# A change to a kernel

A Trainium2 kernel in raw Bass. Each change is traced through the code before it is run; then its result is given, and at the end why.

## The inputs

From the reference program:

~~~python
D_MODEL = 1024
BATCH = 1
SEQ = 512
DEPTH = 2
GRID_W = 64
CTX_LEN = 256
N_BRANCH = 3
MIX_W = 512
HEAD_DIM = 64
N_HEADS = MIX_W // HEAD_DIM
CONV_WIDTH = 3
D_DECAY_LORA = 64
D_AAA_LORA = 64
D_GATE_LORA = 128
NA_ROWS = 8
NA_COLS = 16
D_FF = -(-(8 * D_MODEL) // (3 * 256)) * 256
ROPE_THETA = 10000.0
EPS = 1e-6
LN_X_EPS = 64e-5
NEG_INF = -1e30
C_CONV = 3 * MIX_W
C_RWKV = 3 * MIX_W + D_DECAY_LORA + D_AAA_LORA
C_ATTN = 3 * MIX_W
C_GATE = N_BRANCH * D_MODEL
D_IN = C_CONV + C_RWKV + D_GATE_LORA + C_ATTN + C_GATE
IN_SPLITS = [C_CONV, C_CONV + C_RWKV, C_CONV + C_RWKV + D_GATE_LORA, C_CONV + C_RWKV + D_GATE_LORA + C_ATTN]
RWKV_SPLITS = [MIX_W, 2 * MIX_W, 3 * MIX_W, 3 * MIX_W + D_DECAY_LORA]
kernel_name = 'hybrid_conv_rwkv7_natten_dit'
_drawn_inputs = setup_inputs
def setup_inputs(seed: int = 0) -> dict:
    key = jax.random.key(seed)
    ks = jax.random.split(key, 26)
    f32 = jnp.float32
    def nrm(k, shape, s):
        return s * jax.random.normal(k, shape, f32)
    return {
        'x': nrm(ks[0], (BATCH, SEQ, D_MODEL), 1.0),
        'c': nrm(ks[1], (BATCH, D_MODEL), 1.0),
        'ctx': nrm(ks[2], (BATCH, CTX_LEN, D_MODEL), 1.0),
        'c_ctx': nrm(ks[3], (D_MODEL,), 1.0),
        'w_ada': nrm(ks[4], (DEPTH, D_MODEL, 6 * D_MODEL), D_MODEL ** -0.5),
        'b_ada': nrm(ks[5], (DEPTH, 6 * D_MODEL), 0.01),
        'norm_g': 1.0 + nrm(ks[6], (DEPTH, 4, D_MODEL), 0.05),
        'w_in': nrm(ks[7], (DEPTH, D_MODEL, D_IN), D_MODEL ** -0.5),
        'conv_w': nrm(ks[8], (DEPTH, CONV_WIDTH, MIX_W), CONV_WIDTH ** -0.5),
        'rwkv_mu': jax.random.uniform(ks[9], (DEPTH, 2, C_RWKV), f32, 0.0, 1.0),
        'rwkv_w0': jax.random.uniform(ks[10], (DEPTH, 2, MIX_W), f32, -6.0, 0.0),
        'rwkv_w2': nrm(ks[11], (DEPTH, 2, D_DECAY_LORA, MIX_W), 0.1 * D_DECAY_LORA ** -0.5),
        'rwkv_a0': nrm(ks[12], (DEPTH, 2, MIX_W), 0.1),
        'rwkv_a2': nrm(ks[13], (DEPTH, 2, D_AAA_LORA, MIX_W), 0.5 * D_AAA_LORA ** -0.5),
        'rwkv_kk': 0.85 + nrm(ks[14], (DEPTH, MIX_W), 0.05),
        'rwkv_ka': 1.0 + nrm(ks[15], (DEPTH, MIX_W), 0.05),
        'rwkv_rk': nrm(ks[16], (DEPTH, N_HEADS, HEAD_DIM), 0.1),
        'rwkv_g2': nrm(ks[17], (DEPTH, D_GATE_LORA, MIX_W), D_GATE_LORA ** -0.5),
        'lnx_g': 1.0 + nrm(ks[18], (DEPTH, MIX_W), 0.05),
        'lnx_b': nrm(ks[19], (DEPTH, MIX_W), 0.01),
        'na_rpb': nrm(ks[20], (DEPTH, N_HEADS, 2 * NA_ROWS - 1, 2 * NA_COLS - 1), 0.1),
        'w_up': nrm(ks[21], (DEPTH, N_BRANCH, MIX_W, D_MODEL), MIX_W ** -0.5),
        'w_o': nrm(ks[22], (DEPTH, D_MODEL, D_MODEL), D_MODEL ** -0.5),
        'w_ffn_in': nrm(ks[23], (DEPTH, D_MODEL, 2 * D_FF), D_MODEL ** -0.5),
        'w_ffn_out': nrm(ks[24], (DEPTH, D_FF, D_MODEL), D_FF ** -0.5),
    }
def setup_inputs(seed=0):
    import zlib
    import numpy as np
    out = dict(_drawn_inputs(seed))
    spreads = {}
    factors = {'rwkv_w2': 8.0, 'rwkv_a0': 5.367, 'lnx_g': 6.225, 'lnx_b': 46.086, 'na_rpb': 24.054}
    for name, (base, spread) in spreads.items():
        noise = np.random.default_rng([zlib.crc32(name.encode()), seed]).standard_normal(out[name].shape)
        drawn = base * np.exp(spread * noise) if base else spread * noise
        out[name] = __import__('jax').numpy.asarray(drawn.astype(out[name].dtype))
    for name, factor in factors.items():
        out[name] = (out[name] * factor).astype(out[name].dtype)
    return out
~~~

## The kernel

This version passes the check below. Parts that the changes do not touch are left out, as marked.

~~~python
import math
from contextlib import ExitStack
import numpy as np
import concourse.bass as bass
from concourse import mybir
D, SEQ, CTX, DEPTH, MIX, HD, FF = 1024, 512, 256, 2, 512, 64, 2816
P = 128
T = CTX + SEQ
GW, GR = 64, SEQ // 64
NROW, NCOL = 8, 16
KD, KM, NJ = D // P, MIX // P, FF // P
HP = MIX // P
# ... lines 13 to 66 left out
    def __init__(self, sem, passes=1, per=1, primed=0):
        self.sem, self.passes, self.per, self.primed = sem, passes, per, primed
        self.total = primed + passes * per
    def ready(self, use, i, k=1):
        return i * self.per + (use * self.total + self.primed + k)
    def free(self, use, i, k=1):
        return i * self.per + (use * self.total + k)
def program(nc, a, debug=None):
    F = mybir.dt.float32
    R = mybir.dt.float32r
# ... lines 77 to 80 left out
    with ctx:
        def sb(name, n):
            return ctx.enter_context(nc.sbuf_tensor(name, [P, n], F))
        def sem(name):
            return ctx.enter_context(nc.semaphore(name))
# ... lines 86 to 96 left out
        def both(name, n):
            with nc.sbuf_tensor(name, [P, n], F) as whole:
                pass
            return whole, ctx.enter_context(nc.sbuf_tensor(name + "_rounded", [P, n], R))
        resid, resid_r = both("resid", KD * T)
        hx, hx_r = both("hx", KD * T)
        slots, slots_r = zip(*[both(f"slot{s}", 8 * P) for s in range(4)])
        NA_ = 9216 + 25984
        with nc.sbuf_tensor("arena", [P, NA_], F) as arena:
            pass
        with nc.sbuf_tensor("branches_low", [P, 3 * HP * T], R) as br_lo, nc.sbuf_tensor("branches_high", [P, 3 * HP * T], R) as br_hi:
            pass
        win_hi = ctx.enter_context(nc.sbuf_tensor("branch_weights_high", [P, 3 * 8 * P], R))
        sb("arena_low", NJ * T - 3 * 8 * P)
        hx_hi, hx_lo, w_parts = [ctx.enter_context(nc.sbuf_tensor(name, [P, n], R))
# ... lines 112 to 144 left out
        slab_used = [sem(f"slab_used_{s}") for s in range(4)]
# ... lines 146 to 160 left out
        lora_high = sem("lora_weights_rounded")
# ... lines 162 to 164 left out
        segs_of = lambda l, all_tokens=False: [0, 1] if (l == 0 or all_tokens) else [1]
# ... lines 166 to 172 left out
        def phase_barrier(e, name):
            phase_arrive(e, name)
# ... lines 175 to 181 stand in the diff
            STREAM.append(((l, "ffn_in"), NJ // 2, (1, 1, 1, 1)))
            STREAM.append(((l, "ffn_out"), 2, (1, 5, 5, 0)))
        before, sofar = {}, [0] * 4
        for key, passes, uses in STREAM:
# ... lines 186 to 190 left out
        def wait_slab(pe, l, phase, s, i, k=0):
            pe.wait_ge(slab_full[s], nth(l, phase, s, i, k) * 16 + 16)
        def block(s, j):
            return slots[s][:, j * P:(j + 1) * P]
        def products(outs, blocks, rhs, segs, done_before=None):
# ... lines 196 to 209 left out
        WIN_HI = [win_hi[:, s * 8 * P:(s + 1) * 8 * P] for s in range(3)]
        slab_split = [sem(f"slab_split_{s}") for s in range(2)]
        def hx_product(out, high, low, k, s):
            c0, c1 = SEGS[s]
            w = slice(k * P, (k + 1) * P)
            return split_products(out, high[:, w], low[:, w], MIX_HI[:, k, c0:c1], MIX_LO[:, k, c0:c1], k == 0, k == KD - 1)
        def hx_products(outs, slot, segs, done_before=None):
            for s in segs:
                for k in range(KD):
                    first, last = hx_product(outs[s], WIN_HI[slot], slots_r[slot], k, s)
                    if done_before is not None:
                        first.then_inc(done_before, 1)
                        done_before = None
            return last
        def pair(i, width=(CTX, SEQ)):
            return [bank[i][:, 0:width[0]], bank[i + 1][:, 0:width[1]]]
        def sync_program(sp):
            def load(l, phase, s, i, k, src, cols=8 * P):
                sp.wait_ge(slab_used[s], nth(l, phase, s, i, k) + 1)
# ... lines 229 to 244 stand in the diff
                stage_sp(sp, l, PRO, -1, 0)
                for hp in range(HP - 1):
                    stage_sp(sp, l, BODY, hp, hp + 1)
                stage_sp(sp, l, TAIL, HP - 1, HP)
                tile_load(sp, l, NRW + 3)
# ... lines 250 to 297 left out
            return last
        def add_bias(l, j, n, ps):
# ... lines 300 to 306 stand in the diff
            def rows(j):
                pe.wait_ge(ada_full[j], 16)
                ada_rows(ADA_SLAB[j], bank[2 * (j // 4 % 2)][:, j % 4 * P:(j % 4 + 1) * P])
# ... lines 310 to 357 left out
        def square(act, use, k, src, dst, reuse=True):
# ... lines 359 to 377 left out
        def stats_pe(pe, use, segs, tiles=range(KD)):
# ... lines 379 to 401 left out
        def rest_dve(dve, use, half, k, lo):
# ... lines 403 to 407 left out
            nc.vector.tensor_tensor(rest[:, k, lo:T], WHOLE[half][k % 4][:, lo:T], high[:, k, lo:T], ALU.subtract).then_inc(norm_rest.sem, 1)
# ... lines 409 to 428 left out
        def norm_act(act, use, half, segs):
            for k in range(KD):
# ... lines 431 to 437 left out
                if k % 2 == 0:
                    for s in segs:
# ... lines 440 to 445 stand in the diff
        def add_dve(dve, use, half, segs, Y):
            lo = SEGS[segs[0]][0]
# ... lines 448 to 456 left out
        ZSEG = [(1, 1 + CTX), (2 + CTX, 2 + T)]
        def conv_step(dve, l, i, j):
            def tile(k, s):
                return CT[:, k, SEGS[s][0]:SEGS[s][1]]
# ... lines 461 to 494 left out
        ZR = [rw(T + 3) for _ in range(3)]
        WIDE_AT = rw.at
        wide = rw(10 * W1)
        TMP = [wide[:, i * W1:(i + 1) * W1] for i in range(8)]
# ... lines 499 to 523 left out
        PRO, BODY, TAIL, ATT = "pro", "body", "tail", "attention"
        TILES_IN = {PRO: 11, BODY: 9, TAIL: 6, ATT: 4}
        FIRST_TILE = {(PRO, -1): 0}
# ... lines 527 to 530 left out
        NT = len(TILES)
        NRW = FIRST_TILE[ATT, 0]
# ... lines 533 to 544 left out
        def tile_bank(l, g, s):
            if len(tile_segs(l, g)) == 2:
                return s
            return 1 - sum(len(tile_segs(l, y)) == 1 for y in range(g)) % 2
        def tile_out(l, g, s):
            return bank[6 + tile_bank(l, g, s)][:, 0:SEGS[s][1] - SEGS[s][0]]
# ... lines 551 to 553 left out
        def seg_count(l, g, s):
            return sum(s in tile_segs(x, y) for x in range(l + 1) for y in range(NT if x < l else g + 1))
# ... lines 556 to 582 left out
        rw_tables = sem("rwkv_tables_loaded")
        lora_prod = sem("lora_products")
        lora_copy = sem("lora_copied")
        lora_mix = sem("lora_mixed")
        lora_act = sem("lora_activated")
        w_high = Count(sem("mix_weights_rounded"), NT)
        w_low = Count(sem("mix_weight_rests"), NT)
        seg_prod = [sem(f"tile_products_{s}") for s in range(2)]
        seg_taken = [sem(f"tile_taken_{s}") for s in range(2)]
        spilled = [Count(sem(f"tile_in_dram_{b}"), (spill_no(NRW - 1) + 3 - b) // 3, 16) for b in range(3)]
        att_spilled = [Count(sem(f"attention_tile_in_dram_{b}"), (NT - NRW) // 2, 16) for b in range(2)]
# ... lines 594 to 612 left out
        def weights_high(g):
            return WIN_HI[g % 3] if g < NRW + 3 else WIN_ATT[g % 2]
        class Banks:
            def __init__(self, pe):
                self.pe, self.busy, self.slot_before = pe, [None, None], None
            def free(self, s):
                if self.busy[s] is not None:
                    self.pe.wait_ge(*self.busy[s])
        def tile_steps(pe, l, g, segs, banks_of, mark, rows_due):
            slot = g % 3
            for s in segs:
                for k in range(KD):
                    if k == 0:
                        pe.wait_ge(w_low.sem, w_low.ready(l, g))
                        banks_of.free(tile_bank(l, g, s))
                    first, last = hx_product(tile_out(l, g, s), weights_high(g), slots_r[slot], k, s)
                    if banks_of.slot_before is not None:
                        first.then_inc(slab_used[banks_of.slot_before], 1)
                        banks_of.slot_before = None
                    if k == KD - 1:
                        last.then_inc(seg_prod[s], 1)
# ... lines 634 to 651 left out
        def tile_load(sp, l, g):
            s = g % 3
            sp.wait_ge(slab_used[s], nth(l, "rwkv", s, 0, g // 3) + 1)
            sp.dma_start(slots[s][:, :], a["w_mix"][l, g]).then_inc(slab_full[s], 16)
        def rows_load(sp, c):
            if c < 2:
                sp.wait_ge(slab_used[3], nth(0, "rwkv", 3, 0, 0) + 1)
# ... lines 659 to 661 left out
        def tile_round(act, l, g):
            wait_slab(act, l, "rwkv", g % 3, 0, g // 3)
            nc.scalar.activation(weights_high(g), slots[g % 3][:, :], ACT.Copy).then_inc(w_high.sem, 1)
        def tile_rest(pool, l, g):
            pool.wait_ge(w_high.sem, w_high.ready(l, g))
            for half in (slice(0, 4 * P), slice(4 * P, 8 * P)):
                last = nc.gpsimd.tensor_tensor(slots_r[g % 3][:, half], slots[g % 3][:, half], weights_high(g)[:, half], ALU.subtract)
            last.then_inc(w_low.sem, 1)
# ... lines 670 to 692 stand in the diff
            for s in range(2):
                nc.scalar.activation(ZL[:, ZSEG[s][0]:ZSEG[s][1]], pair(0)[s], ACT.Copy)
            act.drain().then_inc(lora_copy, 1)
# ... lines 696 to 701 stand in the diff
            last.then_inc(lora_act, 1)
        def lora_dve(dve, l):
            for z in [ZL] + ZR:
# ... lines 705 to 727 left out
        def stage_pe(pe, l, st, hp, hq):
            stage = 0 if st == PRO else hp + 1
            at_bank = Banks(pe)
            g0 = FIRST_TILE[st, hp]
            where = [0]
            def mark(name):
                gap_of[l, st, hp, name] = where[0]
            outs = [1, 0] if l == 0 else [1]
            both_done = 2 // len(outs)
            def small(name, s, lhs, rhs, done, taken_by, count=1):
                at_bank.free(s)
                nc.tensor.matmul(pair(6)[s], lhs, rhs, start=True, stop=True).then_inc(done.sem, count)
# ... lines 740 to 742 left out
            def tile(t, part=None):
                g = g0 + t
                segs = [s for s in tile_order(g) if s in tile_segs(l, g) and part in (None, s)]
                def rows_due(k):
                    for c in rows_of(l, g)[(k == 6):(k == 6) + 1] if k in (3, 6) else []:
                        rows_pe(pe, c, at_bank)
                        mark(("rows", c))
                        yield 0.5
                yield from tile_steps(pe, l, g, segs, at_bank, mark, rows_due)
# ... lines 752 to 757 stand in the diff
                    r = slice(64 * x, 64 * x + 64)
                    for s in (1, 0):
# ... lines 760 to 771 left out
            def gate_of_readout():
                for s in outs:
                    yield small("gt", s, SMALL[:, 2 * P:3 * P], SG[:, SEGS[s][0]:SEGS[s][1]], post_pe, (post_act.sem, post_act.ready(l, hp, 2 - s)), both_done)
                nc.tensor.drain().then_inc(small_free.sem, 1)
            def sum_of_readout(j):
                for s in outs:
                    if s == 1:
                        pe.wait_ge(*((post_dve.sem, post_dve.ready(l, hp, 1)) if j == 0 else (post_act.sem, post_act.ready(l, hp, 3))))
                    yield small(("sum", j), s, SAME, TMP[2 * j][:, SEGS[s][0]:SEGS[s][1]], post_pe,
# ... lines 781 to 791 stand in the diff
                    yield from decay_and_rate(1)
                    nc.tensor.drain().then_inc(small_free.sem, 1)
# ... lines 794 to 837 left out
            def weight(t0, t1):
                return sum(KD * sum(COST[s] for s in tile_segs(l, g0 + t)) + 0.5 * len(rows_of(l, g0 + t)) for t in range(t0, t1))
            out_cost = sum(COST[s] for s in outs)
# ... lines 841 to 847 stand in the diff
                spans = [weight(0, 5) / 5] * 5 + [weight(5, 6) + read]
            def fill(b, i, parts):
                where[0] = GAPS * b + i
                filler.upto(sum(spans[:b]) + spans[b] * parts)
# ... lines 852 to 860 left out
            nc.tensor.drain().then_inc(slab_used[at_bank.slot_before], 1)
            for s in range(2):
                at_bank.free(s)
        def blocks_of(st):
            return [st != PRO] * 5 + [st != TAIL]
        def stage_act(act, l, st, hp, hq):
            g0, nt = FIRST_TILE[st, hp], TILES_IN[st]
            at = lambda name: gap_of[l, st, hp, name]
            outs = [1, 0] if l == 0 else [1]
            both_done, lo = 2 // len(outs), SEGS[outs[-1]][0]
            def rounding():
                for g in range(g0 + 2, g0 + nt + 2):
# ... lines 873 to 879 stand in the diff
                    for s in segs:
                        yield at((g, s))
# ... lines 882 to 885 left out
                        act.wait_ge(seg_prod[s], seg_count(l, g, s))
                        dst = ZR[i][:, ZSEG[s][0]:ZSEG[s][1]] if kind == "head" else SPILL[b][:, SEGS[s][0]:SEGS[s][1]]
                        nc.scalar.activation(dst, tile_out(l, g, s), ACT.Copy).then_inc(seg_taken[s], 1)
                    if kind != "head":
                        yield at((g, segs[-1])) + 1
                        act.wait_ge(seg_taken[segs[-1]], seg_count(l, g, segs[-1]))
# ... lines 892 to 927 left out
            def readout():
                yield at("gt")
                act.wait_ge(made.sem, made.ready(l, hq if st == BODY else hp, 8))
                for s in outs:
                    act.wait_ge(post_pe.sem, post_pe.ready(l, hp, 2 - s))
                    nc.scalar.activation(TMP[4][:, SEGS[s][0]:SEGS[s][1]], pair(6)[s], ACT.Copy).then_inc(post_act.sem, both_done)
# ... lines 934 to 938 left out
                for s in outs:
                    act.wait_ge(post_pe.sem, post_pe.ready(l, hp, 6 - s))
                    nc.scalar.activation(TMP[3][:, SEGS[s][0]:SEGS[s][1]], pair(6)[s], ACT.Ln, scale=1.0 / HD, bias=one[:, 1:2]).then_inc(post_act.sem, both_done)
# ... lines 942 to 955 left out
        def stage_dve(dve, l, st, hp, hq):
            g0 = FIRST_TILE[st, hp]
            at = lambda name: gap_of[l, st, hp, name]
            outs = [1, 0] if l == 0 else [1]
            both_done, lo, tlo = 2 // len(outs), SEGS[outs[-1]][0], TSEG[outs[-1]][0]
            def rows():
                for g in range(g0, g0 + TILES_IN[st]):
                    for c in rows_of(l, g):
                        yield at(("rows", c))
# ... lines 965 to 971 stand in the diff
                    elif st == BODY:
                        dve.wait_ge(stored[o].sem, stored[o].ready(l, hp, 64))
                def mix(o, d, out):
                    off = -1 if d == 0 else 1
                    if d == 0:
                        s, g_o = min(tile_segs(l, g0 + HEAD_TILE[o])), g0 + HEAD_TILE[o]
                        dve.wait_ge(seg_taken[s], seg_count(l, g_o, s))
                    c = tlo if o == 0 else 0
                    nc.vector.tensor_tensor(out[:, c:], ZR[HEAD_TILE[o]][:, 1 + off + c:1 + off + W1], ZR[HEAD_TILE[o]][:, 1 + c:1 + W1], ALU.subtract)
                    dve.drain()
                def mixed(o, d, out):
                    c = tlo if o == 0 else 0
                    return nc.vector.scalar_tensor_tensor(out=out[:, c:], in0=out[:, c:], scalar=mu(d, o), in1=ZR[HEAD_TILE[o]][:, 1 + c:1 + W1], op0=ALU.mult, op1=ALU.add)
                for d in range(2):
                    k = 8 * d
                    g = max(g + 1, at((g0, 0)) + 1)
# ... lines 988 to 1013 stand in the diff
                    yield g
                    dve.wait_ge(pre_act.sem, pre_act.ready(l, hq, k + 2))
                    for (t0, t1), (c0, c1) in zip(TSEG, SEGS):
# ... lines 1017 to 1051 stand in the diff
                    dve.drain()
                    if d == 0:
                        g = max(g + 1, at((g0 + 2, 0)) + 1)
# ... lines 1055 to 1068 stand in the diff
                    nc.vector.tensor_tensor(TMP[1], TMP[1], E2, ALU.mult).then_inc(made.sem, 1)
                    assert g < at(("bonus", d))
                    g = at(("bonus", d))
                    yield g
                    for s in outs:
                        (c0, c1), (t0, t1) = SEGS[s], TSEG[s]
# ... lines 1075 to 1094 stand in the diff
                ready = hq if st == BODY else hp
                yield 5 * GAPS - 1
# ... lines 1097 to 1102 left out
                for s in outs:
# ... lines 1104 to 1133 left out
        def stage_sp(sp, l, st, hp, hq):
# ... lines 1135 to 1148 left out
            def stage_load(h, n):
# ... lines 1150 to 1153 left out
                for j in range(2):
                    if st != PRO or n:
# ... lines 1156 to 1158 left out
            def next_load(t):
                for c in rows_of(l, g0 + t):
                    if c + 2 < NROWS:
                        rows_load(sp, c + 2)
# ... lines 1163 to 1170 stand in the diff
                    rows_load(sp, 1)
                for t in range(11):
# ... lines 1173 to 1338 left out
        def block_act(act, l, hp, n, between, after_readout, read):
# ... lines 1340 to 1344 left out
            for j in range(2):
# ... lines 1346 to 1350 left out
                nc.scalar.activation(UU[j][:, 4:6].rearrange("p x h t -> p (x h t)"), C[j][:, 2 * P:4 * P], ACT.Copy).then_inc(blk_act[j].sem, 1)
            between(0)
            for j in range(2):
                on_pe(j, 3)
                nc.scalar.activation(WR[j][:, :, 1, :], C[j][:, 0:P].rearrange("p (h j) -> p h j", h=2), ACT.Copy).then_inc(blk_act[j].sem, 1)
            for i in range(1, 11):
                between(i)
            for j in range(2):
                on_pe(j, 14)
                zq = A[j][:, 0:4 * HD].rearrange("p (h o j) -> p h o j", h=2, o=2)
                nc.scalar.activation(ZZ[j], zq[:, :, 0, :], ACT.Copy).then_inc(blk_act[j].sem, 1)
# ... lines 1362 to 1381 left out
        def block_dve(dve, l, hp, n, between):
# ... lines 1383 to 1419 left out
                  .then_inc(blk_dve[j].sem, 1)
            between(12)
# ... lines 1422 to 1429 stand in the diff
            stage_pe(pe, l, TAIL, HP - 1, HP)
        def rwkv_act(act, l):
# ... lines 1432 to 1439 stand in the diff
            stage_act(act, l, TAIL, HP - 1, HP)
        def rwkv_dve(dve, l):
# ... lines 1442 to 1447 left out
            dve.wait_ge(rw_tables, 16 * (l + 1))
            stage_dve(dve, l, PRO, -1, 0)
            for hp in range(HP - 1):
                stage_dve(dve, l, BODY, hp, hp + 1)
# ... lines 1452 to 1458 stand in the diff
                        kind, i = tile_kind(y)
                        if kind == "side" and 3 <= i < 6:
# ... lines 1461 to 1469 left out
        at = Carve(WS0)
# ... lines 1471 to 1479 left out
        at = Carve(ZR_AT)
# ... lines 1481 to 1483 left out
        at = Carve(WIDE_AT + 5 * W1)
# ... lines 1485 to 1494 left out
        at = Carve(NJ * T + 2 * KD * T + 2 * 8 * P)
# ... lines 1496 to 1498 left out
        at = Carve(SPILL_ATT_AT)
# ... lines 1500 to 1537 left out
        def attn_pe(pe, l):
            at_bank, where, rows_left = Banks(pe), [0], []
            ps = pairs(l)
            def mark(name):
                gap_of[l, ATT, 0, name] = where[0]
# ... lines 1543 to 1619 left out
            nc.tensor.drain().then_inc(slab_used[at_bank.slot_before], 1)
# ... lines 1621 to 1625 left out
        def attn_act(act, l):
# ... lines 1627 to 1633 left out
            def eviction():
                for g in range(NRW, NT):
                    segs = [s for s in (1, 0) if s in tile_segs(l, g)]
                    y, b = spill_no(g), spill_no(g) % 2
                    for s in segs:
# ... lines 1639 to 1641 left out
                        act.wait_ge(seg_prod[s], seg_count(l, g, s))
                        nc.scalar.activation(SPILL_ATT[b][:, SEGS[s][0]:SEGS[s][1]], tile_out(l, g, s), ACT.Copy).then_inc(seg_taken[s], 1)
# ... lines 1644 to 1769 left out
        def copy_out(dve, l, hp, ps, p):
# ... lines 1771 to 1773 left out
            if lat:
                g0 = 3 - g
# ... lines 1776 to 1801 left out
        def attn_pool(pool, l):
# ... lines 1803 to 1805 left out
            for hp in range(HP):
# ... lines 1807 to 1809 left out
                g0 = FIRST_TILE[ATT, hp]
# ... lines 1811 to 1825 left out
        BR_HI, BR_LO = [x[:, :].rearrange("p (n k t) -> p n k t", n=3, k=HP) for x in (br_hi, br_lo)]
        GATE = [mg(3 * T).rearrange("p (n t) -> p n t", n=3) for _ in range(2)]
        MT = NSQ[0]
        W_HI, W_LO = [[w_parts[:, (2 * n + b) * 8 * P:(2 * n + b + 1) * 8 * P] for b in range(2)] for n in range(2)]
# ... lines 1830 to 1846 left out
        def merge_pe(pe, l):
            pe.sem_inc(m_prod.sem, 2)
            def six(i, opening):
                for u in range(NM):
# ... lines 1851 to 1862 left out
                    for s in segs_of(l):
                        c0, c1 = SEGS[s]
                        for k in range(KM):
                            w = slice(k * P, (k + 1) * P)
                            _, last = split_products(pair(2 * (u % 4))[s], W_HI[u % 2][:, w], W_LO[u % 2][:, w], BR_HI[:, n, k, c0:c1], BR_LO[:, n, k, c0:c1],
# ... lines 1868 to 1927 left out
        def merge_dve(dve, l):
# ... lines 1929 to 1934 left out
            with dve.Fori(0, KD // 2) as i:
                for u in range(NM):
# ... lines 1937 to 1951 left out
                    if n == 2:
# ... lines 1953 to 1955 left out
                        nc.vector.tensor_tensor(rest, whole, high, ALU.subtract).then_inc(mg_split.sem, 1)
# ... lines 1957 to 1994 left out
        def out_act(act, l):
            segs, use = segs_of(l), 4 * l + 1
            act.preload_act_table_set(LOGEXP)
            for m in range(KD + 1):
                if m < KD:
# ... lines 2000 to 2003 left out
                    nc.scalar.activation(W_HI[m % 2], slots[m % 4][:, :], ACT.Copy).then_inc(y_high.sem, 1)
# ... lines 2005 to 2008 left out
        def out_pool(pool, l):
            for m in range(KD):
                pool.wait_ge(y_high.sem, y_high.ready(l, 0, m + 1))
                nc.gpsimd.tensor_tensor(W_LO[m % 2], slots[m % 4][:, :], W_HI[m % 2], ALU.subtract).then_inc(y_low.sem, 1)
                pool.drain().then_inc(slab_used[m % 4], 1)
# ... lines 2014 to 2017 left out
        MID_HI, MID_LO = [[x[:, b * 2 * T:(b + 1) * 2 * T].rearrange("p (k t) -> p k t", k=2) for b in range(2)] for x in (hx_hi, hx_lo)]
# ... lines 2019 to 2038 left out
        OUT_HI, OUT_LO = W_HI + [hx_r[:, 4 * T:4 * T + 8 * P]], W_LO + [hx_r[:, 4 * T + 8 * P:4 * T + 16 * P]]
        def ffn_pe(pe, l):
# ... lines 2041 to 2066 left out
            def slab(h, m, s, idx):
# ... lines 2068 to 2070 left out
                for t in range(4):
# ... lines 2072 to 2075 left out
                    for k in range(2):
                        w = slice((k * 4 + t) * P, (k * 4 + t + 1) * P)
                        for seg in segs:
                            c0, c1 = SEGS[seg]
                            _, last = split_products(pair(2 * t)[seg], OUT_HI[b][:, w], OUT_LO[b][:, w], MID_HI[b][:, k, c0:c1], MID_LO[b][:, k, c0:c1],
# ... lines 2081 to 2089 left out
        def ffn_round(act, l, i, u):
            wait_slab(act, l, "ffn_in", u, i)
            return nc.scalar.activation(W_HI[u % 2], slots[u][:, :], ACT.Copy).then_inc(f_high.sem, 1)
        def ffn_act(act, l):
# ... lines 2094 to 2107 left out
            def slab(h, m, s, idx):
                wait_slab(act, l, "ffn_out", s, h, idx)
                act.wait_ge(o_used, slab_no(l, h, m) + 1)
                nc.scalar.activation(OUT_HI[part(h, m, s)], slots[s][:, :], ACT.Copy).then_inc(o_high, 1)
# ... lines 2112 to 2117 left out
            def copy_half(h):
                for t in range(4):
                    act.wait_ge(g_prod, 8 * l + 4 * h + t + 1)
# ... lines 2121 to 2126 stand in the diff
            nc.gpsimd.tensor_tensor(W_LO[u % 2], slots[u][:, :], W_HI[u % 2], ALU.subtract).then_inc(f_low.sem, 1)
            pool.drain().then_inc(slab_used[u], 1)
        def ffn_pool(pool, l):
# ... lines 2130 to 2134 left out
            def slab(h, m, s, idx):
                pool.wait_ge(o_high, slab_no(l, h, m) + 1)
                nc.gpsimd.tensor_tensor(OUT_LO[part(h, m, s)], slots[s][:, :], OUT_HI[part(h, m, s)], ALU.subtract).then_inc(o_low, 1)
                pool.drain().then_inc(slab_used[s], 1)
            for h in range(2):
                each_out_slab(pool, h, slab)
        def ffn_dve(dve, l):
# ... lines 2142 to 2150 left out
            def slab(h, m, s, idx):
# ... lines 2152 to 2156 left out
                nc.vector.tensor_tensor(MID_LO[b][:, :, lo:T], src, MID_HI[b][:, :, lo:T], ALU.subtract).then_inc(o_mid, 1)
# ... lines 2158 to 2167 left out
        def _(pe):
            for s in range(4):
                pe.sem_inc(slab_used[s], 1)
# ... lines 2171 to 2185 left out
        def _(sp):
            sync_program(sp)
            for k in range(KD):
                sp.wait_ge(added.sem, added.ready(2 * DEPTH - 1, k))
# ... lines 2190 to 2192 left out
        def _(act):
# ... lines 2194 to 2209 left out
        def _(dve):
# ... lines 2211 to 2235 left out
        def _(pool):
# ... lines 2237 to 2239 left out
            for l in range(DEPTH):
                lora_pool(pool, l)
                wait_rest(pool, 2 * l, KD - 1)
                pool.dma_start(RC, a["rwkv_tables"]).then_inc(rw_tables, 16)
# ... lines 2244 to 2260 left out
def layout(x, c, ctx, c_ctx, w_ada, b_ada, norm_g, w_in, conv_w, rwkv_mu, rwkv_w0, rwkv_w2, rwkv_a0, rwkv_a2,
# ... lines 2262 to 2273 left out
    for l in range(DEPTH):
# ... lines 2275 to 2294 left out
        mix = head(0) + list(gt[0:8])
# ... lines 2296 to 2321 left out
def build(nc):
    F = mybir.dt.float32
# ... lines 2324 to 2341 left out
~~~

## The check

Each version is built for the chip and then run in the instruction-level simulator with its race detector on. The run must end, and the outputs must be finite and agree with the reference within bounds. A version can fail by a data race, a semaphore race, a deadlock, NaN or inf, wrong values, a read of memory that it has not written, or a refusal by the build. The simulator fills memory that was never written with NaN and refuses most reads of bytes that still belong to an earlier tile.

## Change 1, to the kernel above

~~~diff
--- before.py
+++ after.py
@@ -175,7 +175,7 @@
             phase_wait(e, name)
         STREAM = []
         for l in range(DEPTH):
-            STREAM.append(((l, "lora"), 1, (1, 1, 0, 0)))
+            STREAM.append(((l, "lora"), 1, (0, 0, 1, 1)))
             STREAM.append(((l, "rwkv"), 1, (20, 20, 20, 0)))
             STREAM.append(((l, "merge"), KD // 2, (2, 2, 2, 0)))
             STREAM.append(((l, "out"), 2, (1, 1, 1, 1)))
@@ -229,16 +229,21 @@
                 sp.dma_start(slots[s][:, 0:cols], src.rearrange("a p n -> p (a n)")).then_inc(slab_full[s], 16)
             def tile(name, l, j):
                 return a[name][l, bass.ds(j, 1), :, :]
-            def lora_load(l):
-                for s in range(2):
-                    load(l, "lora", s, 0, 0, a["w_lora"][l, s:s + 1, :, :])
+            def lora_load(l, s):
+                load(l, "lora", LORA_SLOT[s], 0, 0, a["w_lora"][l, s:s + 1, :, :])
             for j in range(2 * KD):
                 sp.dma_start(ADA_SLAB[j], a["w_ada"][0, j]).then_inc(ada_full[j], 16)
                 if j == KD - 1:
-                    lora_load(0)
+                    lora_load(0, 0)
+                    lora_load(0, 1)
+            for g in range(2):
+                tile_load(sp, 0, g)
             for l in range(DEPTH):
                 if l:
-                    lora_load(l)
+                    lora_load(l, 0)
+                    for g in range(2):
+                        tile_load(sp, l, g)
+                    lora_load(l, 1)
                     for k in range(KD):
                         sp.wait_ge(added.sem, added.ready(1, k))
                         sp.dma_start(a["resid_dram"][:, k * T:(k + 1) * T], RES[:, k, :]).then_inc(tile_moved[k], 16)
@@ -300,7 +305,7 @@
             return nc.vector.tensor_tensor(MOD[l][:, bass.ds(j, n), :], ps.rearrange("p (j s) -> p j s", s=2),
                                            bada[:, bass.ds(j + l * NADA, n)].unsqueeze(2).to_broadcast([P, n, 2]), ALU.add)
         ROWS0 = arena[:, NJ * T:NJ * T + 4 * P]
-        ADA_SLAB = [hx[:, j * 8 * P:(j + 1) * 8 * P] for j in range(6)] + [arena[:, (2 + j) * 8 * P:(3 + j) * 8 * P] for j in range(10)]
+        ADA_SLAB = [hx[:, j * 8 * P:(j + 1) * 8 * P] for j in range(6)] + [arena[:, j * 8 * P:(j + 1) * 8 * P] for j in (3, 4, 5, 6, 7, 8, 9, 10, 11, 14)]
         STATS_AFTER = {0: (0, 1), 1: (2,), 2: (3, 4), 3: (5,), 4: (6, 7)}
         def opening_pe(pe):
             pe.wait_ge(silu_done, 1)
@@ -440,6 +445,8 @@
                         gain, shift = affine(use, half, k, s)
                         last = nc.scalar.activation(of_norm(half)[0][:, k, SEGS[s][0]:SEGS[s][1]], NTMP[half][k % 2][:, SEGS[s][0]:SEGS[s][1]], ACT.Identity, bias=shift, scale=gain)
                     last.then_inc(norm_high["act"].sem, 1)
+                if use == 0 and k in (1, 5):
+                    tile_round(act, 0, k // 4)
         def wait_normed(pe, use, k):
             wait_high(pe, use, k)
             wait_rest(pe, use, k)
@@ -670,23 +677,42 @@
         def tile_order(g):
             st, _, t = TILES[g]
             return [0, 1] if (st, t) in ((BODY, 8), (TAIL, 5)) else [1, 0]
+        LORA_SLOT = [3, 2]
+        LORA_HI = [w_parts[:, 3 * 8 * P:4 * 8 * P], WIN_HI[2]]
         def lora_pe(pe, l):
-            pe.wait_ge(slab_split[0], l + 1)
-            for k in range(KD):
-                wait_normed(pe, 2 * l, k)
-                for s in range(2):
-                    _, last = hx_product(pair(0)[s], WIN_HI[0], slots_r[0], k, s)
-            last.then_inc(lora_prod, 1)
-            pe.wait_ge(slab_split[1], l + 1)
-            hx_products(pair(2), 1, segs_of(l), slab_used[0]).then_inc(lora_prod, 1)
-            nc.tensor.drain().then_inc(slab_used[1], 1)
+            lag = 1 if l else 3
+            for k in range(KD + lag):
+                if k < KD:
+                    wait_normed(pe, 2 * l, k)
+                    for x, segs in ((0, [0, 1]), (1, segs_of(l))):
+                        if k == 0:
+                            pe.wait_ge(slab_split[x], l + 1)
+                        for s in segs:
+                            _, last = hx_product(pair(2 * x)[s], LORA_HI[x], slots_r[LORA_SLOT[x]], k, s)
+                        if k == KD - 1:
+                            last.then_inc(lora_prod, 1)
+                if k == lag:
+                    pe.wait_ge(w_low.sem, w_low.ready(l, 0))
+                if k >= lag:
+                    for s in tile_order(0):
+                        _, last = hx_product(tile_out(l, 0, s), weights_high(0), slots_r[0], k - lag, s)
+                        if k - lag == KD - 1:
+                            last.then_inc(seg_prod[s], 1)
+            for x in (1, 0):
+                nc.tensor.drain().then_inc(slab_used[LORA_SLOT[x]], 1)
         def lora_round(act, l, s):
-            wait_slab(act, l, "lora", s, 0, 0)
-            nc.scalar.activation(WIN_HI[s], slots[s][:, :], ACT.Copy).then_inc(lora_high, 1)
+            wait_slab(act, l, "lora", LORA_SLOT[s], 0, 0)
+            nc.scalar.activation(LORA_HI[s], slots[LORA_SLOT[s]][:, :], ACT.Copy).then_inc(lora_high, 1)
         def lora_pool(pool, l):
+            if l:
+                for g in range(2):
+                    tile_rest(pool, l, g)
             for s in range(2):
                 pool.wait_ge(lora_high, 2 * l + s + 1)
-                nc.gpsimd.tensor_tensor(slots_r[s][:, :], slots[s][:, :], WIN_HI[s], ALU.subtract).then_inc(slab_split[s], 1)
+                nc.gpsimd.tensor_tensor(slots_r[LORA_SLOT[s]][:, :], slots[LORA_SLOT[s]][:, :], LORA_HI[s], ALU.subtract).then_inc(slab_split[s], 1)
+            if l == 0:
+                for g in range(2):
+                    tile_rest(pool, l, g)
         def lora_act_(act, l):
             act.wait_ge(lora_mix, 3 * l + 1)
             act.wait_ge(lora_prod, 2 * l + 1)
@@ -696,6 +722,9 @@
             act.wait_ge(lora_prod, 2 * l + 2)
             for s in segs_of(l):
                 nc.scalar.activation(SG[:, SEGS[s][0]:SEGS[s][1]], pair(2)[s], ACT.Sigmoid)
+            for s in tile_order(0):
+                act.wait_ge(seg_prod[s], seg_count(l, 0, s))
+                nc.scalar.activation(ZR[0][:, ZSEG[s][0]:ZSEG[s][1]], tile_out(l, 0, s), ACT.Copy).then_inc(seg_taken[s], 1)
             for d in range(2):
                 act.wait_ge(lora_mix, 3 * l + 2 + d)
                 last = nc.scalar.activation(LD[0:64, d, :], LD[0:64, d, :], ACT.Tanh)
@@ -752,6 +781,8 @@
                 if part in (None, tile_order(g)[1]):
                     at_bank.slot_before = g % 3
             def decay_and_rate(d):
+                if d == 0 and st == PRO:
+                    pe.wait_ge(lora_act, l + 1)
                 if d == 0:
                     pe.wait_ge(small_full, (l * (HP + 1) + stage) * 16 + 16 if st == PRO else hp * 16 + (l * (HP + 1) + 2) * 16)
                 for x in range(2):
@@ -781,11 +812,14 @@
                                 (post_dve.sem, post_dve.ready(l, hp, 3 - s)) if j == 0 else (post_act.sem, post_act.ready(l, hp, 5 - s)), both_done)
             def steps():
                 if st == PRO:
-                    yield from tile(0)
+                    for s in tile_order(0):
+                        at_bank.busy[tile_bank(l, 0, s)] = (seg_taken[s], seg_count(l, 0, s))
+                        mark((0, s))
+                    at_bank.slot_before = 0
+                    yield from tile(1)
                     yield from decay_and_rate(0)
-                    yield from tile(1)
+                    yield from tile(2)
                     yield from key_norm(0)
-                    yield from tile(2)
                     yield from tile(3)
                     yield from bonus_sum(0)
                     yield from tile(4)
@@ -841,7 +875,7 @@
             prep, read = 6 * 1.25 * sum(COST) + 2 * 1.25 * out_cost, 3 * 1.25 * out_cost
             filler = Filler(steps())
             if st == PRO:
-                spans = [(weight(0, 9) + prep) / 5] * 5 + [weight(9, 11)]
+                spans = [(weight(1, 9) + prep) / 5] * 5 + [weight(9, 11)]
             elif st == BODY:
                 spans = [(weight(0, 9) + prep + read) / 6] * 6
             else:
@@ -873,7 +907,7 @@
                     yield at((g - 2, 1))
                     tile_round(act, l, g)
             def eviction():
-                for g in range(g0, g0 + nt):
+                for g in range(g0 + (st == PRO), g0 + nt):
                     kind, i = tile_kind(g)
                     segs = [s for s in tile_order(g) if s in tile_segs(l, g)]
                     y, b = spill_no(g), spill_no(g) % 3
@@ -965,7 +999,7 @@
                         rows_dve(dve, c)
             def preparation():
                 mu = lambda d, o: vec[:, bass.ds(hq + (V_MU + (d * 3 + o) * HP), 1)]
-                g = 0
+                g, pace = 0, 0 if st == PRO else 1
                 def before_writing(o, d):
                     if d == 1:
                         dve.wait_ge(stored[o].sem, stored[o].ready(l, hq, 32))
@@ -988,26 +1022,26 @@
                     yield g
                     before_writing(1, d)
                     mix(1, d, TMP[1])
-                    g += 1
+                    g += pace
                     yield g
                     mixed(1, d, TMP[1])
                     dve.drain()
-                    g += 1
+                    g += pace
                     yield g
                     nc.vector.tensor_scalar(TMP[7], TMP[1], vec[:, bass.ds(hq + V_KK, 1)], None, ALU.mult).then_inc(pre_dve.sem, 1)
                     if d:
                         before_writing(2, d)
-                        g += 1
+                        g += pace
                         yield g
                         mix(0, d, TMP[0])
-                        g += 1
+                        g += pace
                         yield g
                         mixed(0, d, TMP[0])
                         before_writing(0, d)
-                        g += 1
+                        g += pace
                         yield g
                         mix(2, d, TMP[2])
-                        g += 1
+                        g += pace
                         yield g
                         mixed(2, d, TMP[2]).then_inc(made.sem, 1)
                     g = max(g + 1, at(("a", d)) + 1)
@@ -1017,35 +1051,42 @@
                         sl = slice(None) if d == 0 else slice(None, None, -1)
                         nc.vector.tensor_tensor_scan(TMP[4][:, t0:t1][:, sl], KEEP[d][:, c0:c1][:, sl], TMP[3][:, t0:t1][:, sl], 0.0, ALU.mult, ALU.add)
                     dve.drain()
-                    g += 1
+                    g += pace
                     yield g
                     before_writing(3, d)
                     nc.vector.tensor_tensor(E3, TMP[4], TMP[3], ALU.subtract).then_inc(pre_dve.sem, 1)
+                    if d == 0 and st == PRO:
+                        g = max(g + 1, at((g0 + 1, outs[-1])) + 1)
+                        yield g
+                        mix(0, d, TMP[0])
+                        g += pace
+                        yield g
+                        mixed(0, d, TMP[0])
                     assert g < at(("norm", d))
                     g = at(("norm", d))
                     yield g
                     for s in (1, 0):
                         dve.wait_ge(pre_prod.sem, pre_prod.ready(l, hq, k + 6 - s))
                         nc.vector.tensor_scalar(TMP[6][:, TSEG[s][0]:TSEG[s][1]], pair(6)[s], 1e-24, None, ALU.max).then_inc(pre_dve.sem, 1)
-                    if d == 0:
+                    if d == 0 and st != PRO:
                         g = max(g + 1, at((g0 + 1, outs[-1])) + 1)
                         yield g
                         before_writing(2, d)
                         mix(0, d, TMP[0])
-                        g += 1
+                        g += pace
                         yield g
                         mixed(0, d, TMP[0])
-                    g += 1
+                    g += pace
                     yield g
                     dve.wait_ge(pre_act.sem, pre_act.ready(l, hq, k + 4))
                     if d:
                         dve.drain()
                     nc.vector.tensor_scalar(TMP[3], TMP[5], vec[:, bass.ds(hq + V_KA, 1)], omka[:, bass.ds(hq, 1)], ALU.mult, ALU.add)
                     dve.drain()
-                    g += 1
+                    g += pace
                     yield g
                     nc.vector.tensor_tensor(TMP[1], TMP[1], TMP[3], ALU.mult).then_inc(pre_dve.sem, 1)
-                    g += 1
+                    g += pace
                     yield g
                     dve.wait_ge(pre_act.sem, pre_act.ready(l, hq, k + 8))
                     nc.vector.tensor_tensor(TMP[7], TMP[7], TMP[6], ALU.mult)
@@ -1055,14 +1096,14 @@
                         yield g
                         before_writing(0, d)
                         mix(2, d, TMP[2])
-                        g += 1
+                        g += pace
                         yield g
                         mixed(2, d, TMP[2]).then_inc(made.sem, 1)
-                    g += 1
+                    g += pace
                     yield g
                     nc.vector.scalar_tensor_tensor(out=TMP[6][:, tlo:], in0=TMP[0][:, tlo:], scalar=vec[:, bass.ds(hq + V_RK, 1)], in1=TMP[1][:, tlo:], op0=ALU.mult, op1=ALU.mult)\
                       .then_inc(pre_dve.sem, 1)
-                    g += 1
+                    g += pace
                     yield g
                     if l:
                         dve.drain()
@@ -1075,20 +1116,20 @@
                         dst = bonus(hq)[:, c0:c1] if d == 0 else TMP[6][:, c0:c1]
                         dve.wait_ge(pre_prod.sem, pre_prod.ready(l, hq, k + 8 - s))
                         nc.vector.tensor_tensor(dst, pair(6)[s], TMP[2][:, t0:t1], ALU.mult).then_inc(pre_dve.sem, both_done)
-                    g += 1
+                    g += pace
                     yield g
                     nc.vector.tensor_tensor(TMP[0][:, tlo:], TMP[0][:, tlo:], TMP[4][:, tlo:], ALU.mult).then_inc(made.sem, 1)
-                    g += 1
+                    g += pace
                     yield g
                     nc.vector.scalar_tensor_tensor(out=E3, in0=TMP[7], scalar=-1.0, in1=E3, op0=ALU.mult, op1=ALU.mult).then_inc(made.sem, 1)
-                    g += 1
+                    g += pace
                     yield g
                     nc.vector.tensor_tensor(TMP[5], TMP[7], TMP[5], ALU.mult)
                     dve.drain()
-                    g += 1
+                    g += pace
                     yield g
                     nc.vector.tensor_tensor(TMP[5], TMP[5], E2, ALU.mult).then_inc(made.sem, 1)
-                g += 1
+                g += pace
                 yield g
                 nc.vector.tensor_tensor(bonus(hq)[:, lo:T], bonus(hq)[:, lo:T], TMP[6][:, lo:T], ALU.add)
             def readout():
@@ -1163,8 +1204,7 @@
                 tile_load(sp, l, g0 + t + 3)
             g0 = FIRST_TILE[st, hp]
             if st == PRO:
-                for t in range(3):
-                    tile_load(sp, l, t)
+                tile_load(sp, l, 2)
                 small_load(True)
                 if l == 0:
                     rows_load(sp, 0)
@@ -1422,8 +1462,6 @@
             between(13)
         def rwkv_pe(pe, l):
             lora_pe(pe, l)
-            pe.wait_ge(lora_act, l + 1)
-            pe.wait_ge(rw_tables, 16 * (l + 1))
             stage_pe(pe, l, PRO, -1, 0)
             for hp in range(HP - 1):
                 stage_pe(pe, l, BODY, hp, hp + 1)
@@ -1432,8 +1470,6 @@
             for d in range(2):
                 act.sem_inc(blk_act[d].sem, 2)
             lora_act_(act, l)
-            for g in range(2):
-                tile_round(act, l, g)
             stage_act(act, l, PRO, -1, 0)
             for hp in range(HP - 1):
                 stage_act(act, l, BODY, hp, hp + 1)
@@ -1452,7 +1488,7 @@
             stage_dve(dve, l, TAIL, HP - 1, HP)
         def rwkv_pool(pool, l):
             tail = FIRST_TILE[TAIL, HP - 1]
-            for g in range(NRW + 2):
+            for g in range(2, NRW + 2):
                 if g == tail + 3:
                     pool.wait_ge(made.sem, made.ready(l, HP - 1, 10))
                     for y in range(NT):
@@ -2121,6 +2157,9 @@
                     evict_and_square(act, l, 1, 4 * l + 3, 4 * h + t, pair(2 * t), YF[:, 4 * h + t], segs_of(l), h == 1 and t >= 2)
             each_out_slab(act, 0, slab, begun=True)
             each_out_slab(act, 1, slab, lambda: copy_half(0))
+            if l < DEPTH - 1:
+                for g in range(2):
+                    tile_round(act, l + 1, g)
             copy_half(1)
         def ffn_rest(pool, l, i, u):
             pool.wait_ge(f_high.sem, f_high.ready(l, i, u + 1))
~~~

### Trace

1. Hunks in order.
- `STREAM` lora uses move from slots 0,1 to slots 2,3.
- sp loads lora halves by `LORA_SLOT` and issues tiles 0 and 1 before the layer's remaining work.
- `ADA_SLAB` uses arena slabs 3 to 11 and 14.
- `norm_act` rounds tile 0 at k=1 and tile 1 at k=5, for use 0.
- Lora high parts go to `w_parts` slab 3 and `WIN_HI[2]`. `lora_pe` interleaves lora halves (banks 0 to 3) with tile 0 (banks 6, 7).
- `lora_pool` takes over two `tile_rest` calls, and `lora_act_` evicts tile 0 to `ZR[0]`.
- In PRO, `decay_and_rate(0)` waits `lora_act`; tile 0 becomes bookkeeping; the order and the spans change.
- Eviction skips tile 0 in PRO. DVE uses `pace`, 0 in PRO, and moves `mix(0)` before the norm.
- `stage_sp` loads only tile 2. PE loses its waits on `lora_act` and `rw_tables`.
- `rwkv_act` loses the rounding of tiles 0, 1; `rwkv_pool` starts at g=2; `ffn_act` rounds the next layer's tiles 0, 1 before `copy_half(1)`.

2. Do the slot counts agree? `slab_used` is primed to 1. In layer 0, lora on slots 3 and 2 has nth 0 and waits 1. Tiles 0 and 1 on slots 0, 1 have nth 0 and wait 1. Tile 2 on slot 2 has nth 1 and waits 2, which comes from `nc.tensor.drain().then_inc(slab_used[LORA_SLOT[x]], 1)`. Tile 3 on slot 0 has nth 1 and waits 2. That increment comes from `at_bank.slot_before = 0` followed by tile 1's `first.then_inc`. There are 11+27+6+16 = 60 tiles, 20 per slot, so the stream entry stays right.

3. Slot 3 also holds rows data. `rows_load` waits `nth(0, "rwkv", 3, 0, 0) + 1`, now 2, so it follows the lora drain. "out" on slot 3 waits 2 too, already met. Its order behind the last rows reader rests on omitted lines, as it did when its threshold was 1.

4. Are the rounded lora weights overwritten? `win_hi` takes the start of the freed arena, columns 0 to 3071. The ADA slabs now start at 3072, so none touches `WIN_HI[2]`. Slab 14 covers 14336 to 15359, below NJ*T = 16896 and `ROWS0`. Tile 2's rounding into `WIN_HI[2]` needs `slab_full[2]`, whose load waited for the PE drain. What else lives in slab 14 or in `w_parts` slab 3 during the norm and during the tables' DMA is in omitted carving lines.

5. `w_parts` slab 3 is `W_LO[1]`, which is also `OUT_LO[1]`. In layer 1 PE could still be reading it from ffn_out. The call of `lora_round` is not printed. If it follows `ffn_act` on ACT, `copy_half(1)` has waited `act.wait_ge(g_prod, 8 * l + 4 * h + t + 1)` for h=1, t=3, which is behind PE's last read.

6. `ffn_act` writes `WIN_HI[0]` and `[1]`, arena columns 0 to 2047, where the FFN middle appears to lie (NJ*T columns from 0, tiles 0 to 2). DVE reads those for slabs m=0 and 1 of half 1. ACT has by then finished slab m=10, having waited `act.wait_ge(o_used, slab_no(l, h, m) + 1)`. This puts PE past about m=7, and PE needs DVE's splits first. The overwrite is ordered.

7. Could that early rounding deadlock? Tile 0 and 1 loads of layer 1 wait for the last releases of slots 0 and 1, from pool's `pool.drain().then_inc(slab_used[s], 1)` in ffn_out. Pool needs only `o_high` and free parts, both independent of `copy_half(1)`. In sp, slot 3's lora load comes first and needs only the ffn_in release. The `added.ready(1, k)` waits come after all these loads. No cycle appears in the printed lines.

8. In layer 0 pool does the lora splits, then `tile_rest` 0 and 1, which wait `w_high` 1 and 2 from ACT at k=1 and k=5. PE at k=3 waits `w_low` 1. ACT does not wait for PE products inside the norm in the printed lines. In layer 1 pool does `tile_rest` first, waiting `w_high` 61 and 62, which `ffn_act` supplies before any lora work. Both orders match their producers.

9. PSUM in `lora_pe`: six groups are open at once, in banks 0, 1, 2, 3, 6, 7. The Trainium skill's PSUM page says `first_mm` clears only its own bank's bits, so none clears another's. Old readers of 6 and 7 in layer 1 were ACT's `copy_half(1)`, which precedes the norm through its statistics. Whether a statistic still sits in bank 2, 3, 6 or 7 while normalisation runs is in omitted lines.

10. Is tile 0 always two segments? DVE begins with `mix(1, ...)` after `at((g0, 0)) + 1`, and `mix(0)` after `g0 + 1` with `outs[-1]`. So tile 0 is the key, needing both segments, and the unfiltered `tile_order(0)` = [1, 0] is right. `seg_prod` and `seg_taken` get one increment each per segment. Eviction starts at tile 1, so nothing is counted twice. In layer 1 tile 1 has one segment, in bank 1, and `busy[1]` holds tile 0's take.

11. The `ZR[0]` eviction writes the `ZSEG` interiors behind `lora_mix` 3l+1, the same gate as ZL. DVE's `mix` waits `seg_taken`. PRO still marks `(0, 0)` and `(0, 1)` through `mark((0, s))`, so the `at` lookups for rounding tile 2 and for DVE exist.

12. Removed waits. `lora_act` is now waited before the first use of `LD`, in `decay_and_rate(0)`; `SG` was written earlier on ACT's same stream. `rw_tables`: DVE still waits it before `stage_dve`. PE's key norm follows ACT's square, which follows DVE's `pre_dve`, so a table operand there is ordered transitively. Decay products take small weights under `small_full`. Whether ACT reads a table between decay and norm is not printed; its visible bias in `readout` is a `one` column.

13. DVE move: `before_writing(2, 0)` was a no-op in PRO, since only d=1 and BODY wait. `mix` drains before `mixed`. `TMP[0]` is read for the bonus after the later `dve.drain()` behind `TMP[3]`. Same-engine order holds.

14. Does `pace` 0 risk a cycle? DVE reaches its waits at earlier gaps, before later `rows_dve` work. A cycle needs ACT to sit on an eviction blocked behind a rows bank before it supplies `pre_act` k+8. ACT's preparation is omitted. The rows work of PRO comes at tile 8 at the earliest, after `bonus_sum(1)`, which leaves room. The asserts: tile 2 now lies between "a" and "norm", about eight gaps at roughly one k step per gap. `g < at(("norm", d))` gains slack where `mix(0)` was inserted.

15. Weighing: counts, slot reuse, bank ownership and the ffn overlap close on printed lines. The riskiest new access is the rounding into `WIN_HI[0]` in `ffn_act` over the FFN middle, closed by the `o_used` wait. What remains open is placement of `w_parts` slab 3 against hidden buffers, and the PRO pacing. A pass is the likelier forecast; a race on hidden storage would be next, then a deadlock.

Verdict before the run: it passes the check (chance of passing: 70 in 100).

### Result

The version passed the check.

## Why change 1 passed

A near version failed with a data race:

~~~text
RaceCondition: Single-core race (core 0)
READ(arena) without proper synchronization with prior op WRITE(branch_weights_high) which is Activation instruction #19, but this READ is only synchronized with Activation instructions through #17.
Prior Instruction I-24138 : ACT Activation wait:S[slab_full_2]>=16 out=[dt.float32r@branch_weights_high_set+2048:[[3072, 128], [1, 1024]]] in=[dt.float32@slot2_set:[[1024, 128], [1, 1024]], 0, 1, 0] func=ActivationFunctionType.Copy  update:S[lora_weights_rounded]++1
[cut]
~~~

From that version to this one:

~~~diff
--- before.py
+++ after.py
@@ -306,5 +306,5 @@
                                            bada[:, bass.ds(j + l * NADA, n)].unsqueeze(2).to_broadcast([P, n, 2]), ALU.add)
         ROWS0 = arena[:, NJ * T:NJ * T + 4 * P]
-        ADA_SLAB = [hx[:, j * 8 * P:(j + 1) * 8 * P] for j in range(6)] + [arena[:, (2 + j) * 8 * P:(3 + j) * 8 * P] for j in range(10)]
+        ADA_SLAB = [hx[:, j * 8 * P:(j + 1) * 8 * P] for j in range(6)] + [arena[:, j * 8 * P:(j + 1) * 8 * P] for j in (3, 4, 5, 6, 7, 8, 9, 10, 11, 14)]
         STATS_AFTER = {0: (0, 1), 1: (2,), 2: (3, 4), 3: (5,), 4: (6, 7)}
         def opening_pe(pe):
~~~

The easiest place to break is where the second lora half's high part goes. `LORA_HI[1]` is `WIN_HI[2]`, columns 2048 to 3071 of `win_hi`, which is laid over the start of the freed `arena`. `lora_round` waits only for its own slab; nothing printed makes it wait for the opening's ADA products.

The line that keeps it right is `ADA_SLAB`. Its arena slabs are now 3 to 11 and 14, so they start at column 3072, past `win_hi`.

The near version kept `arena[:, (2 + j) * 8 * P:(3 + j) * 8 * P]`. At j = 0 that is columns 2048 to 3071. The message names that write: `branch_weights_high_set+2048`, 1024 columns, waiting `slab_full_2>=16` and incrementing `lora_weights_rounded`. The READ of `arena` is ordered only through Activation #17, while the write is #19. The reader is not named; likely it is PE's `ada_rows` on `ADA_SLAB[6]`.

In the kernel before the change the same slab list was safe, because the lora halves went to `WIN_HI[0]` and `WIN_HI[1]`, columns 0 to 2047.

The rule, from the code and the message, is that overlaid SBUF tensors used by two engines, at least one of them writing, need either disjoint bytes or a wait. Here disjointness does the work.

The trace in hindsight. The forecast was right. Step 4 decided it: win_hi ends at column 3071, the ADA slabs start at 3072. Step 15 ranked the `ffn_act` rounding as riskier, though the near run failed at step 4's place.

Step 9 is false for layer 1: "six groups are open at once". `segs_of(1)` is [1], so there are five; six holds for layer 0.

Steps 5 and 9 left hidden call order and statistics banks open; step 6's place for the FFN middle and its PE progress were inferred. Steps 12 and 14 leaned on omitted ACT preparation and estimated gaps. For the simulator, the pass settles the doubts on slab 14, `w_parts` slab 3 and PRO pacing; the chip is not run.

To carry over. When a rounded weight moves to another part of an overlaid buffer and its writer waits only for its own input, compare its column range with every earlier tenant still being read, here the opening's ADA slabs.
